# A change to a kernel

A Trainium2 kernel in Tile. Each change is traced through the code before it is run; then its result is given, and at the end why.

## The inputs

From the reference program:

~~~python
D_MODEL = 1024
BATCH = 1
SEQ = 256
DEPTH = 2
N_MIXERS = 4
HEAD_DIM = 64
N_HEADS_GROUP = D_MODEL // (N_MIXERS * HEAD_DIM)
GROUP_WIDTH = N_HEADS_GROUP * HEAD_DIM
MIX_WIDTH = N_MIXERS * GROUP_WIDTH
Q_BLK = 128
GRID_W = 64
NA_ROWS = 8
NA_COLS = 16
DIFF_QK_DIM = HEAD_DIM // 2
DIL_PATTERNS = ((128, 1), (512, 4), (2048, 16))
MLA_Q_RANK = D_MODEL // 4
MLA_KV_RANK = D_MODEL // 8
MLA_NOPE = HEAD_DIM
MLA_ROPE = HEAD_DIM // 2
MLA_V = HEAD_DIM
ROPE_THETA = 10000.0
T5_BUCKETS = 32
T5_MAX_DIST = 1024
T5_HEADS = 2 * N_HEADS_GROUP
D_FF = ((8 * D_MODEL + 3 * 256 - 1) // (3 * 256)) * 256
IN_WIDTH = 9 * GROUP_WIDTH + MLA_Q_RANK + MLA_KV_RANK + MLA_ROPE
EPS = 1e-6
SB_HEADS = D_MODEL // HEAD_DIM
SW_Q_HEADS = D_MODEL // HEAD_DIM
SW_KV_HEADS = max(1, SW_Q_HEADS // 8)
SW_GROUP = SW_Q_HEADS // SW_KV_HEADS
SW_IN = (SW_Q_HEADS + 2 * SW_KV_HEADS) * HEAD_DIM
WINDOW = 128
BLOCK = 128
ROPE_THETA_2 = 500000.0
ROT_DIM = HEAD_DIM // 4
N_MIXERS_2 = 2
def setup_inputs(seed=0):
    out = dict(first_inputs(seed))
    for name, value in second_inputs(seed + 1).items():
        if name != "x":
            out[name + "_2"] = value
    return out
def setup_inputs(seed=0):
    import zlib
    import numpy as np
    out = dict(_drawn_inputs(seed))
    spreads = {}
    factors = {'na_rpb': 3.742,
     'mla_q_norm': 8.0,
     'mla_kv_norm': 5.839,
     'norm_gains_2': 2.668,
     'sw_q_gain_2': 8.0,
     'sw_k_gain_2': 8.0,
     'sw_sinks_2': 125.171}
    for name, (base, spread) in spreads.items():
        noise = np.random.default_rng([zlib.crc32(name.encode()), seed]).standard_normal(out[name].shape)
        drawn = base * np.exp(spread * noise) if base else spread * noise
        out[name] = __import__('jax').numpy.asarray(drawn.astype(out[name].dtype))
    for name, factor in factors.items():
        out[name] = (out[name] * factor).astype(out[name].dtype)
    return out
~~~

## The kernel

This version passes the check below. Parts that the changes do not touch are left out, as marked.

~~~python
import math
from contextlib import ExitStack
import numpy as np
import concourse.bass as bass
import concourse.tile as tile
from concourse import mybir
from concourse._compat import with_exitstack
F32 = mybir.dt.float32
F32R = mybir.dt.float32r
BF16 = mybir.dt.bfloat16
I32 = mybir.dt.int32
AF = mybir.ActivationFunctionType
ALU = mybir.AluOpType
PSUM = bass.MemoryType.PSUM
D = 1024
# ... lines 16 to 19 left out
EPS = 1e-6
# ... lines 21 to 23 left out
def weight_units():
    units = []
    def add(key, name, idx, k0, nk, c0, nc):
        units.append((key, name, idx, k0, nk, c0, nc))
    def ffn(tag, gate, up, down):
        def dn(f):
            add((tag, "d", f), down[0], down[1], f, 1, 0, D)
        for part, (name, idx, c) in (("g", gate), ("u", up)):
            for j in range(2):
                add((tag, part, "head", j), name, idx, 4 * j, 4, c, 256)
        for f in range(2, NF):
            add((tag, "g", f), gate[0], gate[1], 0, 8, gate[2] + f * 128, 128)
            if f == 3:
                dn(0)
            add((tag, "u", f), up[0], up[1], 0, 8, up[2] + f * 128, 128)
            if f >= 3:
# ... lines 40 to 47 stand in the diff
            else:
                c = qc if part == "q" else kc
                for j in range(2):
                    add((tag, part, j), name, idx, 0, 8, c + 128 * j, 128)
# ... lines 52 to 62 stand in the diff
    for i in range(DEPTH):
        n = "ffn_w_gate_up_2"
# ... lines 65 to 71 stand in the diff
            for g in (4, 0, 1, 2, 3):
                for j in range(2):
                    add((("sw", g), j), "sw_w_in_2", (0,), 4 * j, 4, 256 * g, 256)
            for k in range(8):
                add((("swo",), k), "sw_w_out_2", (0,), k, 1, 0, D)
        ffn(("ffn2", i, 1), (n, (i, 1), 0), (n, (i, 1), DFF), ("ffn_w_down_2", (i, 1)))
    return units
# ... lines 79 to 96 left out
R_SU = R_MK + 256
# ... lines 98 to 127 left out
def t5_buckets():
    rel = np.arange(-255, 256)
    n = np.abs(rel)
    large = 8 + (np.log(np.maximum(n, 1) / 8) / math.log(128) * 8).astype(np.int64)
    return np.where(rel > 0, 16, 0) + np.where(n < 8, n, np.minimum(large, 15))
def two_pi_parts():
    parts, rest = [], 2 * math.pi
    for _ in range(4):
        m, e = math.frexp(rest)
        part = math.ldexp(math.floor(m * 256), e - 8)
        parts.append(part)
        rest -= part
    parts.append(float(np.float32(rest)))
    return parts
@with_exitstack
def kernel_body(ctx: ExitStack, tc: tile.TileContext, x_in, wst, gains, rows, pos, rpb, t5, cst_in, out):
    nc = tc.nc
    PE, ACT, DVE, POOL = nc.tensor, nc.scalar, nc.vector, nc.gpsimd
    pc = ctx.enter_context(tc.tile_pool(name="const", bufs=1))
    wk = ctx.enter_context(tc.tile_pool(name="work", bufs=2))
    pp = ctx.enter_context(tc.tile_pool(name="psum", bufs=4, space=PSUM))
    units = weight_units()
    chunks = []
    at = 0
    slot = []
    for c0 in range(0, len(units), UNITS_PER_CHUNK):
        group = units[c0:c0 + UNITS_PER_CHUNK]
# ... lines 155 to 157 left out
            o += u[4] * u[6]
        chunks.append((at, o))
        at += 128 * o
    index = {u[0]: n for n, u in enumerate(units)}
# ... lines 162 to 167 stand in the diff
        t = wk.tile([128, n], F32, name="raw", tag="raw", bufs=RAW_BUFS)
        nc.sync.dma_start(out=t, in_=wst[off:off + 128 * n].rearrange("(p n) -> p n", p=128))
        raw[c] = t
    def split_piece(n):
        ch, o, w = slot[n]
        while done["load"] <= min(ch + RAW_BUFS - 1, len(chunks) - 1):
            load_chunk(done["load"])
            done["load"] += 1
        hi = wk.tile([128, w], F32R, name="wh", tag="wh", bufs=W_BUFS)
        lo = wk.tile([128, w], F32R, name="wl", tag="wl", bufs=W_BUFS)
        src = raw[ch][:, o:o + w]
        ACT.activation(out=hi, in_=src, func=AF.Copy)
        DVE.tensor_tensor(out=lo, in0=src, in1=hi.bitcast(F32), op=ALU.subtract)
        split[n] = (hi, lo)
        if n + 1 == len(slot) or slot[n + 1][0] != ch:
            del raw[ch]
    def ahead(n):
        while done["split"] <= min(n, len(units) - 1):
            split_piece(done["split"])
            done["split"] += 1
    def unit(key):
# ... lines 189 to 204 stand in the diff
    identb = pc.tile([128, 128], BF16, name="identb")
    bias_d = pc.tile([128, 4, 384], F32, name="bias_d")
    bias_c = pc.tile([128, 4, 384], F32, name="bias_c")
# ... lines 208 to 230 stand in the diff
        while gain_n[0] <= min(n, 10):
            t = wk.tile([128, D], F32, name="gb", tag="gb", bufs=2)
            POOL.dma_start(out=t, in_=gains[gain_n[0]:gain_n[0] + 1, :].broadcast_to([128, D]))
            gain_t[gain_n[0]] = t
            gain_n[0] += 1
    def x_rstd(i):
        ss = small(2, "ss")
        for j in range(2):
# ... lines 239 to 247 stand in the diff
        for j in range(2):
            xn = wk.tile([128, 512], F32, name="xn", tag="p", bufs=3)
            sl = slice(j * 512, (j + 1) * 512)
            DVE.scalar_tensor_tensor(out=xn, in0=x[:, i, sl], scalar=r, in1=gain_t[n][:, sl], op0=ALU.mult, op1=ALU.mult)
# ... lines 252 to 263 left out
    def finish(i, banks, scale, nxt):
        for j in range(2):
            residual(i, j, banks[i][j], scale)
        if nxt == 4:
            r = x_rstd(i)
            for j in range(2):
                sl = slice(j * 512, (j + 1) * 512)
                DVE.scalar_tensor_tensor(out=x[:, i, sl], in0=x[:, i, sl], scalar=r, in1=gain_t[4][:, sl], op0=ALU.mult, op1=ALU.mult)
            nxt = 5
        if nxt is not None:
            norm_pre(nxt, i)
        else:
            for j in range(2):
                sl = slice(j * 512, (j + 1) * 512)
                nc.sync.dma_start(out=out[0, i * 128:(i + 1) * 128, sl], in_=x[:, i, sl])
    def residual(i, j, ps, scale=None):
        sl = slice(j * 512, (j + 1) * 512)
        if scale is None:
            DVE.tensor_tensor(out=x[:, i, sl], in0=ps, in1=x[:, i, sl], op=ALU.add)
        else:
            DVE.scalar_tensor_tensor(out=x[:, i, sl], in0=ps, scalar=scale, in1=x[:, i, sl], op0=ALU.mult, op1=ALU.add)
    def mm3(ps, lh, ll, rh, rl, first, last):
        PE.matmul(ps, lhsT=lh, rhs=rh, start=first, stop=False)
        PE.matmul(ps, lhsT=ll, rhs=rh, start=False, stop=False)
        PE.matmul(ps, lhsT=lh, rhs=rl, start=False, stop=last)
    def gemm_a(key, ps):
        wh, wl = unit(key)
        for k in range(8):
            sl = slice(k * 128, (k + 1) * 128)
            mm3(ps, wh[:, sl], wl[:, sl], hh[:, :, k, :], hl[:, :, k, :], k == 0, k == 7)
            if k == 3:
                yield
        free(key)
        yield
    def gemm_b(keys, outs, n, nk, tiles=(0, 1)):
        for i in tiles:
            for u, key in enumerate(keys):
                wh, wl = unit(key)
                for kk in range(nk):
                    k = u * nk + kk
                    sl = slice(kk * n, (kk + 1) * n)
                    mm3(outs[i], hh[:, i, k, :], hl[:, i, k, :], wh[:, sl], wl[:, sl], k == 0, k == 7)
# ... lines 306 to 340 stand in the diff
    def act_tiles():
        return (wk.tile([128, 256], F32R, name="ah", tag="ah", bufs=8),
                wk.tile([128, 256], F32R, name="al", tag="al", bufs=8))
    def drain(gen):
        for _ in gen:
            pass
    def ffn(tag, scale, nxt):
        if tag == ("ffn", 0):
            load_hank(1)
        acts = {}
        heads = [gbank("gu") for _ in range(2)]
        for i in range(2):
            for part, c in (("g", 0), ("u", 256)):
# ... lines 354 to 359 stand in the diff
            ACT.activation(out=sg, in_=heads[i][:, 0:256], func=AF.Silu)
            DVE.tensor_tensor(out=sg, in0=heads[i][:, 256:512], in1=sg, op=ALU.mult)
            sgs.append(sg)
        order = [(tag, "d", f) for f in range(NF)]
        down = rows_steps(order, lambda c: acts.get(c), scale, nxt)
        def steps(n):
            for _ in range(n):
                next(down, None)
        for f in range(2, NF):
            ps = gbank("gu")
            drain(gemm_a((tag, "g", f), ps[:, 0:256]))
            if f == 2:
# ... lines 372 to 375 left out
                for g in range(2):
                    acts[g] = act_tiles()
                    hilo(pt[:, g * 256:(g + 1) * 256], *acts[g])
# ... lines 379 to 385 left out
            DVE.tensor_tensor(out=sg, in0=ps[:, 256:512], in1=sg, op=ALU.mult)
            acts[f] = act_tiles()
            hilo(sg, *acts[f])
            if 3 <= f < NF - 1:
# ... lines 390 to 425 stand in the diff
                                     scalar=1e30 if start is None else start,
                                     op0=ALU.add, op1=ALU.min, accum_out=mn[:, b:b + 1])
            ACT.activation(out=p[:, sl], in_=t[:, sl], func=AF.Exp, scale=-1.0, bias=mn[:, b:b + 1],
                           accum_out=sm[:, b:b + 1])
    HALVES = (slice(0, 256), slice(256, 512))
    def transposed_p(p, n):
        ps = gbank("pT")
        return ps
    na_t, hanks = {}, {}
    def load_hank(l):
        hanks[l] = []
        for h in range(4):
            t = wk.tile([128, 6, 64], F32, name="hank", tag="cat", bufs=4)
            for rl in range(2):
                POOL.dma_start(out=t[(1 - rl) * 64:(2 - rl) * 64],
                               in_=bass.AP(rpb.tensor, rpb.offset + ((l * 4 + h) * 15 + 5 - rl) * 127,
# ... lines 442 to 452 left out
    def first_attention(l, nxt):
        marks = {}
        vt, qt, kt = {}, {}, {}
# ... lines 456 to 461 stand in the diff
                    yield from gemm_a((("mix", l, m), part, j), ps[:, j * 256:(j + 1) * 256])
                t = wk.tile([128, 2, 256], F32, name="qk", tag="qk", bufs=6)
# ... lines 464 to 478 stand in the diff
        def all_fill():
            yield from qkv_fill(1, 32.0 ** -0.5)
            yield from qkv_fill(0, 0.125)
            yield from qkv_fill(2, 0.125)
            yield from out_fill()
        fill = Filler(all_fill())
# ... lines 485 to 488 left out
        def low(i):
            ps = dbank("low")
            for u, key in enumerate(lows):
                wh, wl = unit(key)
                for kk in range(2):
                    k = 2 * u + kk
                    sl = slice(kk * 416, (kk + 1) * 416)
                    mm3(ps[:, 0:416], hh[:, i, k, :], hl[:, i, k, :], wh[:, sl], wl[:, sl], k == 0, k == 7)
                if i == 1:
                    free(key)
            ss = small(2, "ss")
            jk = wk.tile([128, 512], F32, name="junk", tag="t", bufs=3)
# ... lines 501 to 509 stand in the diff
            DVE.scalar_tensor_tensor(out=c[:, 256:384], in0=ps[:, 256:384], scalar=r[:, 1:2],
                                     in1=row[:, R_MK + 128 * l:R_MK + 128 * (l + 1)], op0=ALU.mult, op1=ALU.mult)
            kc = wk.tile([128, 4, 96], F32, name="kcat", tag="cat", bufs=4)
            t = wk.tile([128, 2, 2, 16], F32, name="rt", tag="rt2", bufs=1)
            src = ps[:, 384:416].rearrange("p (a b) -> p a b", a=2)
            for j in range(2):
                cs = cst[:, C_RK + 32 * i + 16 * j:C_RK + 32 * i + 16 * j + 16].unsqueeze(1).to_broadcast([128, 2, 16])
                DVE.tensor_tensor(out=t[:, j], in0=src, in1=cs, op=ALU.mult)
            def four(ap):
                return ap.unsqueeze(1).to_broadcast([128, 4, 16])
            POOL.tensor_tensor(out=kc[:, :, 64:80], in0=four(t[:, 0, 0, :]), in1=four(t[:, 1, 1, :]), op=ALU.subtract)
            POOL.tensor_tensor(out=kc[:, :, 80:96], in0=four(t[:, 0, 1, :]), in1=four(t[:, 1, 0, :]), op=ALU.add)
            kcat.append(kc)
# ... lines 523 to 528 left out
        def up(i):
            ps = dbank("uq")
            wh, wl = unit((("uq", l), 0))
            for k in range(2):
                sl = slice(k * 384, (k + 1) * 384)
                mm3(ps[:, 0:384], cqh[:, i, k, :], cql[:, i, k, :], wh[:, sl], wl[:, sl], k == 0, k == 1)
            p2 = dbank("ukv")
            vh, vl = unit((("ukv", l), 0))
            mm3(p2, cqh[:, i, 2, :], cql[:, i, 2, :], vh, vl, True, True)
            if i == 1:
                free((("uq", l), 0))
                free((("ukv", l), 0))
            q3 = ps[:, 0:384].rearrange("p (h d) -> p h d", h=4)
            qc = wk.tile([128, 4, 96], F32, name="qcat", tag="cat", bufs=4)
            ACT.activation(out=qc[:, :, 0:64], in_=q3[:, :, 0:64], func=AF.Copy, scale=96.0 ** -0.5)
            t = wk.tile([128, 2, 4, 2, 16], F32, name="rtq", tag="rtq", bufs=1)
            for j in range(2):
                cs = cst[:, C_RQ + 32 * i + 16 * j:C_RQ + 32 * i + 16 * j + 16]
                cs = cs.unsqueeze(1).unsqueeze(1).to_broadcast([128, 4, 2, 16])
                DVE.tensor_tensor(out=t[:, j], in0=q3[:, :, 64:96].rearrange("p h (a b) -> p h a b", a=2), in1=cs, op=ALU.mult)
            POOL.tensor_tensor(out=qc[:, :, 64:80], in0=t[:, 0, :, 0, :], in1=t[:, 1, :, 1, :], op=ALU.subtract)
            POOL.tensor_tensor(out=qc[:, :, 80:96], in0=t[:, 0, :, 1, :], in1=t[:, 1, :, 0, :], op=ALU.add)
            k3 = p2.rearrange("p (h d) -> p h d", h=4)
            ACT.activation(out=kcat[i][:, :, 0:64], in_=k3[:, :, 0:64], func=AF.Copy)
            DVE.tensor_copy(out=v3[:, i].rearrange("p (h d) -> p h d", h=4), in_=k3[:, :, 64:128])
            qcat.append(qc)
        def cat_t(cat, store, hp):
            ps = gbank("tp")
            for h in range(2):
                for i in range(2):
                    o = (2 * h + i) * 128
                    PE.transpose(ps[0:96, o:o + 128], cat[i][:, 2 * hp + h, :], ident)
            t = wk.tile([128, 2, 256], F32, name="qk", tag="qk", bufs=6)
# ... lines 562 to 568 stand in the diff
        up(0)
        low_t(1, c1)
        fill(2)
        up(1)
        if l == 0:
            prepare_more()
        fill(3)
        for hp in range(2):
            cat_t(qcat, qt, hp)
            cat_t(kcat, kt, hp)
            fill(1)
        vt[3] = v3
        state = {}
        def scores(m, h, c=None):
            ps = gbank("s")
            for i in range(2):
                if m == 3:
                    q, k, pr = qt[3, h // 2][:, h % 2], kt[3, h // 2][:, h % 2], slice(0, 96)
                elif c is None:
                    q, k, pr = qt[m][:, h // 2], kt[m][:, h // 2], slice((h % 2) * 64, (h % 2) * 64 + 64)
                else:
                    o = (h % 2) * 64 + 32 * c
                    q, k, pr = qt[m][:, h // 2], kt[m][:, h // 2], slice(o, o + 32)
                PE.matmul(ps[:, i * 256:(i + 1) * 256], lhsT=q[pr, i * 128:(i + 1) * 128], rhs=k[pr, :], start=True, stop=True)
            p = wk.tile([128, 512], F32, name="p", tag="p", bufs=3)
            mn, sm, rc = small(2, "mn"), small(2, "sm"), small(2, "rc")
            if m == 3:
                DVE.tensor_reduce(out=mn, in_=ps.rearrange("p (a b) -> p a b", a=2), axis=mybir.AxisListType.X, op=ALU.max)
                DVE.tensor_scalar(out=mn, in0=mn, scalar1=-1.0, scalar2=None, op0=ALU.mult)
# ... lines 598 to 620 left out
        def plain_head(m, h):
# ... lines 622 to 631 left out
            def s3():
# ... lines 633 to 637 left out
                for kk in range(2):
                    PE.matmul(ps[o:o + 64, 0:256], lhsT=vt[m][:, kk, h * 64:(h + 1) * 64], rhs=pt[:, kk * 256:(kk + 1) * 256],
                              start=kk == 0, stop=kk == 1)
                if h % 2 == 1:
                    a = act_tiles()
                    hilo(ps[:, 0:256], *a)
                    mix[base + h // 2] = a
            return s1, s2, s3
        def diff_head(h):
            def s1():
                fill.until(("qkv", 1))
                p0, r0 = scores(1, h, 0)
                for i in range(2):
                    DVE.tensor_scalar(out=p0[:, HALVES[i]], in0=p0[:, HALVES[i]], scalar1=r0[:, i:i + 1], scalar2=None, op0=ALU.mult)
                fill()
                p1, r1 = scores(1, h, 1)
                DVE.tensor_scalar(out=r1, in0=r1, scalar1=lam[:, l:l + 1], scalar2=-1.0, op0=ALU.mult, op1=ALU.mult)
                for i in range(2):
                    DVE.scalar_tensor_tensor(out=p0[:, HALVES[i]], in0=p1[:, HALVES[i]], scalar=r1[:, i:i + 1],
                                             in1=p0[:, HALVES[i]], op0=ALU.mult, op1=ALU.add)
# ... lines 658 to 660 left out
            def s3():
                pt = state.pop((1, h))
                if h == 0:
                    state[1, "o"] = dbank("o1")
                ps = state[1, "o"]
                for i in range(2):
                    for kk in range(2):
                        PE.matmul(ps[:, i * 256 + h * 64:i * 256 + (h + 1) * 64],
                                  lhsT=pt[:, (kk * 2 + i) * 128:(kk * 2 + i + 1) * 128],
                                  rhs=vt[1][:, kk, h * 64:(h + 1) * 64], start=kk == 0, stop=kk == 1)
                if h == 3:
                    sq = wk.tile([128, 512], F32, name="sq", tag="t", bufs=3)
# ... lines 673 to 680 stand in the diff
                                      in1=r.unsqueeze(2).to_broadcast([128, 8, 64]), op=ALU.mult)
                    POOL.tensor_tensor(out=on3, in0=on3, in1=row[:, R_SU + 64 * l:R_SU + 64 * (l + 1)].unsqueeze(1).to_broadcast([128, 8, 64]),
                                       op=ALU.mult)
                    state[1, "on"] = on
            return s1, s2, s3
        def diff_out():
# ... lines 687 to 691 left out
            for j in range(2):
                a = act_tiles()
                hilo(ps[:, j * 256:(j + 1) * 256], *a)
                mix[2 + j] = a
        def nothing():
            pass
        tasks = [plain_head(3, h) for h in range(4)] + [diff_head(h) for h in range(4)]
        tasks += [plain_head(0, h) for h in range(2)]
        last = plain_head(0, 1)
        s1, s2, s3 = tasks[-1]
        def s3b():
            s3()
# ... lines 704 to 710 stand in the diff
        mix = [None] * 8
        ACT.preload_act_table_set("natural_log_exp_and_others")
        def group(g):
            ps = dbank("v")
            keys = [(("sb", g), "v", j) for j in range(2)]
            gen = gemm_b(keys, [ps[:, 0:256], ps[:, 256:512]], 256, 4)
            yield next(gen)
            yield next(gen)
            if g == 0:
                yield "tile0"
            yield from gen
            t = wk.tile([128, 2, 256], F32, name="v", tag="v", bufs=3)
            ACT.activation(out=t.rearrange("p a b -> p (a b)"), in_=ps, func=AF.Copy)
            vt[g] = t
            for part, store in (("q", qt), ("k", kt)):
                ps = dbank(part)
                for j in range(2):
                    yield from gemm_a((("sb", g), part, j), ps[:, j * 256:(j + 1) * 256])
                t = wk.tile([128, 2, 256], F32, name="qk", tag="qk", bufs=6)
                ACT.activation(out=t.rearrange("p a b -> p (a b)"), in_=ps, func=AF.Copy,
                               scale=0.125 if part == "q" else 1.0)
                store[g] = t
            yield ("qkv", g)
        def out_fill():
            yield from rows_steps([(("sbo",), k) for k in range(8)], lambda c: mix[c], None, nxt)
            yield "out"
        def all_fill():
            for g in range(4):
                yield from group(g)
            yield from out_fill()
# ... lines 741 to 746 stand in the diff
            o = (h % 2) * 64
            pr = slice(o, o + 64)
            def s1():
                fill.until(("qkv", g))
                q, k = qt[g][:, h // 2], kt[g][:, h // 2]
                ps = gbank("z")
                PE.matmul(ps[:, 0:384], lhsT=identb, rhs=maskb, start=True, stop=False)
                PE.matmul(ps[:, 0:256], lhsT=k[pr, 0:128], rhs=q[pr, :], start=False, stop=False)
                PE.matmul(ps[:, 256:384], lhsT=k[pr, 128:256], rhs=q[pr, 128:256], start=False, stop=True)
                a = wk.tile([128, 384], F32, name="az", tag="t", bufs=3)
                ACT.activation(out=a, in_=ps[:, 0:384], func=AF.Abs)
                ACT.activation(out=a, in_=a, func=AF.Exp, scale=-1.0)
                ACT.activation(out=a, in_=a, func=AF.Ln, bias=1.0)
                sp = wk.tile([128, 384], F32, name="sp", tag="p", bufs=3)
                DVE.scalar_tensor_tensor(out=sp, in0=ps[:, 0:384], scalar=0.0, in1=a, op0=ALU.max, op1=ALU.add)
                state[n] = (ps, sp)
            def s2():
                ps, sp = state[n]
                nu, no = cst[:, C_NU:C_NU + 128], cst[:, C_NU:C_NU + 1].to_broadcast([128, 128])
                PE.matmul(ps[:, 0:256], lhsT=nu, rhs=sp[:, 0:256], start=False, stop=False, skip_group_check=True)
                PE.matmul(ps[:, 128:256], lhsT=no, rhs=sp[:, 256:384], start=False, stop=False, skip_group_check=True)
                PE.matmul(ps[:, 256:384], lhsT=nu, rhs=sp[:, 256:384], start=False, stop=True, skip_group_check=True)
                w = wk.tile([128, 384], F32, name="w", tag="pt", bufs=2)
                ACT.activation(out=w, in_=ps[:, 0:384], func=AF.Exp)
                state[n] = w
            def s3():
                w = state.pop(n)
                if h % 2 == 0:
                    state["o"] = gbank("o")
                ps = state["o"]
                PE.matmul(ps[pr, 0:256], lhsT=vt[g][:, 0, h * 64:(h + 1) * 64], rhs=w[:, 0:256], start=True, stop=False)
                PE.matmul(ps[pr, 128:256], lhsT=vt[g][:, 1, h * 64:(h + 1) * 64], rhs=w[:, 256:384], start=False, stop=True)
                if h % 2 == 1:
                    a = act_tiles()
# ... lines 781 to 787 stand in the diff
        mix = [None] * 8
        kT = []
        vv = []
        def normed(ps, heads, gcol, name):
            n = 2 * heads
            sq = wk.tile([128, 2, heads, 64], F32, name="sq", tag="t", bufs=3)
# ... lines 794 to 801 stand in the diff
            y3 = y.rearrange("p i h d -> p (i h) d")
            POOL.tensor_tensor(out=y3, in0=y3, in1=row[:, gcol:gcol + 64].unsqueeze(1).to_broadcast([128, n, 64]), op=ALU.mult)
            for i in range(2):
                y16 = y[:, i, :, 0:16].rearrange("p h (a b) -> p h a b", a=2)
                t = wk.tile([128, 2, heads, 2, 8], F32, name="rts", tag="rtq", bufs=1)
                for j in range(2):
                    POOL.tensor_tensor(out=t[:, j], in0=y16, in1=rope[:, i, j].unsqueeze(1).unsqueeze(1).to_broadcast([128, heads, 2, 8]), op=ALU.mult)
                POOL.tensor_tensor(out=y[:, i, :, 0:8], in0=t[:, 0, :, 0, :], in1=t[:, 1, :, 1, :], op=ALU.subtract)
                POOL.tensor_tensor(out=y[:, i, :, 8:16], in0=t[:, 0, :, 1, :], in1=t[:, 1, :, 0, :], op=ALU.add)
            return y
        def transposed(y):
# ... lines 813 to 817 left out
            t = wk.tile([128, 2, 256], F32, name="qk", tag="qk", bufs=6)
            ACT.activation(out=t.rearrange("p a b -> p (a b)"), in_=ps, func=AF.Copy)
            return t
        def kv_fill():
            ps = dbank("kv")
            gen = gemm_b([(("sw", 4), j) for j in range(2)], [ps[:, 0:256], ps[:, 256:512]], 256, 4)
            yield next(gen)
            yield next(gen)
            yield "tile0"
            yield from gen
            ps3 = ps.rearrange("p (i c) -> p i c", i=2)
            v = wk.tile([128, 2, 128], F32, name="v", tag="v", bufs=3)
            ACT.activation(out=v, in_=ps3[:, :, 128:256], func=AF.Copy)
# ... lines 831 to 833 left out
            POOL.tensor_copy(out=k4.rearrange("p i (h c) d -> p (i h) c d", c=2),
                             in_=y.rearrange("p i h d -> p (i h) d").unsqueeze(2).to_broadcast([128, 4, 2, 64]))
            kT.append(k4)
        def q_fill(g):
            ps = dbank("q")
            yield from gemm_b([(("sw", g), j) for j in range(2)], [ps[:, 0:256], ps[:, 256:512]], 256, 4)
            qn[g] = normed(ps.rearrange("p (i h d) -> p i h d", i=2, h=4), 4, R_QG, "q")
            yield ("q", g)
        def out_fill():
            yield
            yield
            yield from rows_steps([(("swo",), k) for k in range(8)], lambda c: mix[c], None, nxt)
            yield "out"
        def all_fill():
            yield from kv_fill()
            for g in range(4):
                yield from q_fill(g)
            yield from out_fill()
        def q_ready(g):
            if g < 4 and g not in qT:
                fill.until(("q", g))
                qT[g] = transposed(qn.pop(g))
# ... lines 856 to 861 stand in the diff
        state = {}
        WID = (slice(0, 256), slice(256, 384))
        def head(n):
            g, h = divmod(n, 4)
            o = (h % 2) * 64
            pr = slice(o, o + 64)
            kv = n // 8
            def s1():
                q_ready(g)
                q, k = qT[g][:, h // 2], kT[0][:, kv]
                ps = gbank("s")
                PE.matmul(ps[:, 0:256], lhsT=q[pr, 128:256], rhs=k[pr, :], start=True, stop=True)
                PE.matmul(ps[:, 256:384], lhsT=q[pr, 0:128], rhs=k[pr, 0:128], start=True, stop=True)
                t = wk.tile([128, 384], F32, name="t", tag="t", bufs=3)
                p = wk.tile([128, 384], F32, name="p", tag="p", bufs=3)
                mn, sm, rc, es = small(2, "mn"), small(2, "sm"), small(2, "rc"), small(2, "es")
                softmax_rows(ps, WID, t, mn, p, sm, [cst[:, C_SW:C_SW + 256], cst[:, C_SW + 256:C_SW + 384]],
                             start=nsink[:, n:n + 1])
                ACT.activation(out=es, in_=mn, func=AF.Exp, bias=row[:, R_SI + n:R_SI + n + 1])
                DVE.tensor_tensor(out=sm, in0=sm, in1=es, op=ALU.add)
                DVE.reciprocal(out=rc, in_=sm)
                for b in range(2):
                    DVE.tensor_scalar(out=p[:, WID[b]], in0=p[:, WID[b]], scalar1=rc[:, b:b + 1], scalar2=None, op0=ALU.mult)
                state[n] = p
                if h == 3:
                    q_ready(g + 1)
            def s2():
                p = state[n]
                ps = gbank("pT")
                for c, src in enumerate((256, 0, 128)):
                    PE.transpose(ps[:, c * 128:(c + 1) * 128], p[:, src:src + 128], ident)
                pt = wk.tile([128, 384], F32, name="pt", tag="pt", bufs=2)
                ACT.activation(out=pt, in_=ps[:, 0:384], func=AF.Copy)
                state[n] = pt
            def s3():
                pt = state.pop(n)
                if h % 2 == 0:
                    state["o"] = gbank("o")
                ps = state["o"]
                v = vv[0]
                PE.matmul(ps[pr, 0:256], lhsT=v[:, 0, kv * 64:kv * 64 + 64], rhs=pt[:, 0:256], start=True, stop=False)
                PE.matmul(ps[pr, 128:256], lhsT=v[:, 1, kv * 64:kv * 64 + 64], rhs=pt[:, 256:384], start=False, stop=True)
                if h % 2 == 1:
                    a = act_tiles()
# ... lines 906 to 912 stand in the diff
        for h in range(4):
            t = wk.tile([128, 384], F32, name="hank", tag="t", bufs=3)
            POOL.dma_start(out=t, in_=bass.AP(t5.tensor, t5.offset + (h0 + h) * 511, [[1, 128], [1, 384]]))
            ps = gbank("flip")
            PE.matmul(ps[:, 0:384], lhsT=flip, rhs=t, start=True, stop=True)
            if add is None:
                ACT.activation(out=dst[:, h], in_=ps[:, 0:384], func=AF.Copy)
# ... lines 920 to 926 stand in the diff
        ACT.dma_start(out=cst, in_=cst_in[:, 0:C_END])
        POOL.dma_start(out=row, in_=rows.broadcast_to([128, R_END]))
        load_hank(0)
        ahead(3)
# ... lines 931 to 934 left out
    def prepare_more():
        pi = pc.tile([128, 2], I32, name="pi")
        POOL.dma_start(out=pi, in_=pos)
        extra = []
        for c in (C_LC, C_SB):
            t = wk.tile([128, 384], F32, name="extra", tag="p", bufs=3)
            POOL.dma_start(out=t, in_=cst_in[:, c:c + 384])
# ... lines 942 to 944 left out
        DVE.tensor_copy(out=maskb, in_=extra[1])
        DVE.tensor_copy(out=identb, in_=ident)
        DVE.tensor_scalar(out=nsink, in0=row[:, R_SI:R_SI + 16], scalar1=-1.0, scalar2=None, op0=ALU.mult)
        DVE.tensor_scalar(out=row[:, R_QG:R_QG + 64], in0=row[:, R_QG:R_QG + 64], scalar1=0.125, scalar2=None, op0=ALU.mult)
        for l in range(DEPTH):
            li = 0.8 - 0.6 * math.exp(-0.3 * l)
            v = row[:, R_LA + 128 * l:R_LA + 128 * (l + 1)].rearrange("p (a b d) -> p a b d", a=2, b=2)
            pr = pc.tile([128, 2, 32], F32, name=f"lp{l}")
            DVE.tensor_tensor(out=pr, in0=v[:, :, 0, :], in1=v[:, :, 1, :], op=ALU.mult)
            s2 = pc.tile([128, 2], F32, name=f"ls{l}")
# ... lines 955 to 958 left out
            sl = slice(R_SU + 64 * l, R_SU + 64 * (l + 1))
            DVE.tensor_scalar(out=row[:, sl], in0=row[:, sl], scalar1=1.0 - li, scalar2=None, op0=ALU.mult)
        pf = pc.tile([128, 2], F32, name="pf")
        DVE.tensor_copy(out=pf, in_=pi)
# ... lines 963 to 966 left out
        magic = 1.5 * 2.0 ** 23
# ... lines 968 to 989 left out
        for n, (f, args, nxt) in enumerate(stages[:STAGES]):
            f(*args, nxt if n + 1 < STAGES else None)
def layout(inputs):
    a = {k: np.asarray(v) for k, v in inputs.items()}
    parts = []
# ... lines 995 to 997 left out
        for _, name, idx, k0, nk, c, n in us[c0:c0 + UNITS_PER_CHUNK]:
            w = a[name][idx][k0 * 128:(k0 + nk) * 128, c:c + n]
            cols.append(w.reshape(nk, 128, n).transpose(1, 0, 2).reshape(128, nk * n))
        parts.append(np.concatenate(cols, axis=1).reshape(-1))
# ... lines 1002 to 1034 left out
~~~

## The check

Each version is built for the chip and then run in the instruction-level simulator with its race detector on. The run must end, and the outputs must be finite and agree with the reference within bounds. A version can fail by a data race, a semaphore race, a deadlock, NaN or inf, wrong values, a read of memory that it has not written, or a refusal by the build. The simulator fills memory that was never written with NaN and refuses most reads of bytes that still belong to an earlier tile. Tile gives a tile its slot at its first write; tiles of one tag take their slots in the order in which the code first writes them, while other ready work may be reordered; a deadlock over slots is found when the kernel is built.

## Change 1, to the kernel above

~~~diff
--- before.py
+++ after.py
@@ -40,8 +40,8 @@
                 dn(f - 2)
         dn(NF - 2)
         dn(NF - 1)
-    def qkv(tag, name, idx, qc, kc, vc, first):
-        for part in first:
+    def qkv(tag, name, idx, qc, kc, vc, parts="vqk"):
+        for part in parts:
             if part == "v":
                 for j in range(2):
                     add((tag, "v", j), name, idx, 4 * j, 4, vc, 256)
@@ -52,11 +52,13 @@
     for l in range(DEPTH):
         for j in range(4):
             add((("low", l), j), "w_in", (l,), 2 * j, 2, 2304, 416)
-        add((("uq", l), 0), "w_uq", (l,), 0, 2, 0, 384)
-        add((("ukv", l), 0), "w_ukv", (l,), 0, 1, 0, 512)
-        for m in (1, 0, 2):
-            b = 768 * m
-            qkv(("mix", l, m), "w_in", (l,), b, b + 256, b + 512, "qkv")
+        for m, parts in ((1, "v"), (None, ""), (1, "qk"), (0, "vqk"), (2, "vqk")):
+            if m is None:
+                add((("uq", l), 0), "w_uq", (l,), 0, 2, 0, 384)
+                add((("ukv", l), 0), "w_ukv", (l,), 0, 1, 0, 512)
+            else:
+                b = 768 * m
+                qkv(("mix", l, m), "w_in", (l,), b, b + 256, b + 512, parts)
         for k in (6, 7, 2, 3, 0, 1, 4, 5):
             add((("wo", l), k), "w_o", (l,), k, 1, 0, D)
         ffn(("ffn", l), ("w_gate", (l,), 0), ("w_up", (l,), 0), ("w_down", (l,)))
@@ -65,7 +67,7 @@
         ffn(("ffn2", i, 0), (n, (i, 0), 0), (n, (i, 0), DFF), ("ffn_w_down_2", (i, 0)))
         if i == 0:
             for g in range(4):
-                qkv(("sb", g), "sb_w_in_2", (0,), 256 * g, D + 256 * g, 2 * D + 256 * g, "vqk")
+                qkv(("sb", g), "sb_w_in_2", (0,), 256 * g, D + 256 * g, 2 * D + 256 * g)
             for k in range(8):
                 add((("sbo",), k), "sb_w_out_2", (0,), k, 1, 0, D)
         else:
@@ -162,6 +164,7 @@
     raw = {}
     split = {}
     done = {"load": 0, "split": 0}
+    held = [False]
     RAW_BUFS, W_BUFS, LIVE = 3, 7, 6
     def load_chunk(c):
         off, n = chunks[c]
@@ -189,16 +192,18 @@
         n = index[key]
         ahead(n)
         return split[n]
+    def pump(n=99):
+        while n and not held[0] and len(split) < LIVE and done["split"] < len(units):
+            ahead(done["split"])
+            n -= 1
     def free(key):
         del split[index[key]]
-        while len(split) < LIVE and done["split"] < len(units):
-            ahead(done["split"])
+        pump()
     cst = pc.tile([128, C_END], F32, name="cst")
     row = pc.tile([128, R_END], F32, name="row")
     x = pc.tile([128, 2, D], F32, name="x")
     hh = pc.tile([128, 2, 8, 128], F32R, name="hh")
     hl = pc.tile([128, 2, 8, 128], F32R, name="hl")
-    mhalf = pc.tile([128, 8], F32, name="mhalf")
     ident = cst[:, C_ID:C_ID + 128]
     flip = cst[:, C_FL:C_FL + 128]
     maskb = pc.tile([128, 384], BF16, name="maskb")
@@ -208,23 +213,29 @@
     lam = pc.tile([128, 2], F32, name="lam")
     rope = pc.tile([128, 2, 2, 8], F32, name="rope")
     def small(w, name):
-        return wk.tile([128, w], F32, name=name, tag=name, bufs=4)
+        return wk.tile([128, w], F32, name=name, tag=name, bufs=3)
     def gbank(name):
         return pp.tile([128, 512], F32, name=name, tag="g", bufs=4)
     def dbank(name):
         return pp.tile([128, 512], F32, name=name, tag="d", bufs=4)
     def bc(ap, shape):
         return ap.to_broadcast(shape)
-    def rstd_of(v, w):
-        y = small(8, "ry")
-        POOL.tensor_tensor(out=y[:, :w], in0=v, in1=mhalf[:, :w], op=ALU.pow)
-        t = small(8, "rt")
-        DVE.tensor_tensor(out=t[:, :w], in0=y[:, :w], in1=y[:, :w], op=ALU.mult)
-        DVE.tensor_tensor(out=t[:, :w], in0=t[:, :w], in1=v, op=ALU.mult)
-        DVE.tensor_scalar(out=t[:, :w], in0=t[:, :w], scalar1=-0.5, scalar2=1.5, op0=ALU.mult, op1=ALU.add)
-        z = small(8, "rz")
-        DVE.tensor_tensor(out=z[:, :w], in0=y[:, :w], in1=t[:, :w], op=ALU.mult)
-        return z[:, :w]
+    def rsqrt(v, w, div, name):
+        h, i, y = small(8, "rh"), wk.tile([128, 8], I32, name="ri", tag="ri", bufs=2), small(8, name)
+        h, i, y = h[:, :w], i[:, :w], y[:, :w]
+        magic = 0x5F3759DF + (int(round(math.log2(div))) // 2 << 23)
+        DVE.tensor_scalar(out=i, in0=v.bitcast(I32), scalar1=1, scalar2=None, op0=ALU.logical_shift_right)
+        DVE.tensor_scalar(out=y.bitcast(I32), in0=i, scalar1=-1.0, scalar2=float(magic), op0=ALU.mult, op1=ALU.add)
+        DVE.tensor_scalar(out=h, in0=v, scalar1=-0.5 / div, scalar2=None, op0=ALU.mult)
+        t = small(8, "rt")[:, :w]
+        for _ in range(3):
+            if w == 1:
+                DVE.scalar_tensor_tensor(out=t, in0=y, scalar=h, in1=y, op0=ALU.mult, op1=ALU.mult)
+            else:
+                DVE.tensor_tensor(out=t, in0=y, in1=y, op=ALU.mult)
+                DVE.tensor_tensor(out=t, in0=t, in1=h, op=ALU.mult)
+            DVE.scalar_tensor_tensor(out=y, in0=t, scalar=1.5, in1=y, op0=ALU.add, op1=ALU.mult)
+        return y
     gain_t = {}
     gain_n = [0]
     def gains_to(n):
@@ -239,9 +250,8 @@
             jk = wk.tile([128, 512], F32, name="junk", tag="t", bufs=3)
             ACT.activation(out=jk, in_=x[:, i, j * 512:(j + 1) * 512], func=AF.Square, accum_out=ss[:, j:j + 1])
         v = small(1, "sv")
-        DVE.tensor_tensor(out=v, in0=ss[:, 0:1], in1=ss[:, 1:2], op=ALU.add)
-        DVE.tensor_scalar(out=v, in0=v, scalar1=1.0 / D, scalar2=EPS, op0=ALU.mult, op1=ALU.add)
-        return rstd_of(v, 1)
+        DVE.tensor_scalar(out=v, in0=ss[:, 0:1], scalar1=ss[:, 1:2], scalar2=EPS * D, op0=ALU.add, op1=ALU.add)
+        return rsqrt(v, 1, D, "rx")
     xns = {}
     def norm_pre(n, i):
         r = x_rstd(i)
@@ -306,35 +316,46 @@
                 if i == 1:
                     free(key)
                 yield
-    def rows_product(key, ah, al, banks, tiles=(0, 1), first=False, last=False):
+    def rows_product(key, ah, al, banks, i, first=False, last=False, halves=(0, 1)):
         wh, wl = unit(key)
-        for i in tiles:
-            tk = slice(i * 128, (i + 1) * 128)
-            for j in range(2):
-                sl = slice(j * 512, (j + 1) * 512)
-                mm3(banks[i][j], ah[:, tk], al[:, tk], wh[:, sl], wl[:, sl], first, last)
-        if 1 in tiles:
+        tk = slice(i * 128, (i + 1) * 128)
+        for j in halves:
+            sl = slice(j * 512, (j + 1) * 512)
+            mm3(banks[i][j], ah[:, tk], al[:, tk], wh[:, sl], wl[:, sl], first, last)
+        if i == 1 and 1 in halves:
             free(key)
+    SKEW = 5
     def rows_steps(keys, acts, scale, nxt):
         banks = [[dbank("o") for _ in range(2)] for _ in range(2)]
         n = len(keys)
-        for c in range(n - 3):
+        def ready(c):
             while acts(c) is None:
+                yield "wait"
+        for c in range(n - SKEW):
+            yield from ready(c)
+            for i in range(2):
+                rows_product(keys[c], *acts(c), banks, i, first=c == 0)
                 yield
-            for i in range(2):
-                rows_product(keys[c], *acts(c), banks, (i,), first=c == 0)
-                yield
-        for i in range(2):
-            for c in range(n - 3, n):
-                while acts(c) is None:
-                    yield
-                rows_product(keys[c], *acts(c), banks, (i,), last=c == n - 1)
-                yield
-            if i == 0:
-                finish(0, banks, scale, nxt)
+        for c in range(n - SKEW, n - 1):
+            yield from ready(c)
+            rows_product(keys[c], *acts(c), banks, 0)
+            yield
+        rows_product(keys[n - SKEW], *acts(n - SKEW), banks, 1)
+        yield
+        yield from ready(n - 1)
+        rows_product(keys[n - 1], *acts(n - 1), banks, 0, last=True)
+        yield
+        held[0] = True
+        finish(0, banks, scale, nxt)
+        for c in range(n - SKEW + 1, n - 2):
+            rows_product(keys[c], *acts(c), banks, 1)
+        for j in range(2):
+            for c in (n - 2, n - 1):
+                rows_product(keys[c], *acts(c), banks, 1, last=c == n - 1, halves=(j,))
         if nxt is not None:
             norm_post(0)
         finish(1, banks, scale, nxt)
+        held[0] = False
     def hilo(src, hi, lo):
         ACT.activation(out=hi, in_=src, func=AF.Copy)
         DVE.tensor_tensor(out=lo, in0=src, in1=hi.bitcast(F32), op=ALU.subtract)
@@ -354,6 +375,7 @@
                 drain(gemm_b([(tag, part, "head", j) for j in range(2)], {i: heads[i][:, c:c + 256]}, 256, 4, (i,)))
             if i == 0:
                 norm_post(1)
+                pump()
         sgs = []
         for i in range(2):
             sg = wk.tile([128, 256], F32, name="sg", tag="sg", bufs=2)
@@ -390,36 +412,41 @@
                 steps(2)
                 acts.pop(f - 4, None)
         drain(down)
-    def pipeline(tasks, fill, after=None):
+    def pipeline(tasks, fill, rate, lag=1):
         n = len(tasks)
-        for t in range(n + 2):
+        fill.rate = rate
+        for t in range(n + 2 * lag):
             if t < n:
                 tasks[t][0]()
             fill()
-            if 0 <= t - 1 < n:
-                tasks[t - 1][1]()
+            if 0 <= t - lag < n:
+                tasks[t - lag][1]()
             fill()
-            if 0 <= t - 2 < n:
-                tasks[t - 2][2]()
+            if 0 <= t - 2 * lag < n:
+                tasks[t - 2 * lag][2]()
             fill()
     class Filler:
         def __init__(self, gen):
             self.gen = gen
             self.seen = set()
+            self.credit = 0.0
+            self.rate = 1.0
         def step(self):
-            try:
-                v = next(self.gen)
-                if v is not None:
-                    self.seen.add(v)
-                return True
-            except StopIteration:
-                return False
-        def __call__(self, n=1):
-            for _ in range(n):
-                self.step()
+            v = next(self.gen, "end")
+            if v == "end":
+                return None
+            if v is not None:
+                self.seen.add(v)
+            return v != "wait"
+        def __call__(self, n=None):
+            self.credit = min(self.credit + (self.rate if n is None else n), 3.0)
+            while self.credit >= 1.0:
+                self.credit -= 1.0
+                if not self.step():
+                    break
         def until(self, mark):
             while mark not in self.seen:
-                assert self.step(), mark
+                assert self.step() is not None, mark
     def softmax_rows(ps, widths, t, mn, p, sm, bias, start=None):
         for b, (sl, bb) in enumerate(zip(widths, bias)):
             DVE.tensor_tensor_reduce(out=t[:, sl], in0=ps[:, sl], in1=bb, scale=-1.0,
@@ -456,6 +483,11 @@
         mix = {k: None for k in range(8)}
         na = na_t[l]
         def qkv_fill(m, scale):
+            ps = dbank("v")
+            yield from gemm_b([(("mix", l, m), "v", j) for j in range(2)], [ps[:, 0:256], ps[:, 256:512]], 256, 4)
+            t = wk.tile([128, 2, 256], F32, name="v", tag="v", bufs=3)
+            ACT.activation(out=t.rearrange("p a b -> p (a b)"), in_=ps, func=AF.Copy)
+            vt[m] = t
             for part, store in (("q", qt), ("k", kt)):
                 ps = dbank(part)
                 for j in range(2):
@@ -464,15 +496,10 @@
                 ACT.activation(out=t.rearrange("p a b -> p (a b)"), in_=ps, func=AF.Copy,
                                scale=scale if part == "q" else 1.0)
                 store[m] = t
-            ps = dbank("v")
-            yield from gemm_b([(("mix", l, m), "v", j) for j in range(2)], [ps[:, 0:256], ps[:, 256:512]], 256, 4)
-            t = wk.tile([128, 2, 256], F32, name="v", tag="v", bufs=3)
-            ACT.activation(out=t.rearrange("p a b -> p (a b)"), in_=ps, func=AF.Copy)
-            vt[m] = t
             yield ("qkv", m)
         def out_fill():
             while mix[2] is None:
-                yield
+                yield "wait"
             order = (6, 7, 2, 3, 0, 1, 4, 5)
             yield from rows_steps([(("wo", l), k) for k in order], lambda c: mix[order[c]], None, nxt)
             yield "out"
@@ -501,9 +528,9 @@
             ACT.activation(out=jk[:, 0:256], in_=ps[:, 0:256], func=AF.Square, accum_out=ss[:, 0:1])
             ACT.activation(out=jk[:, 256:384], in_=ps[:, 256:384], func=AF.Square, accum_out=ss[:, 1:2])
             v = small(2, "sw")
-            DVE.tensor_scalar(out=v[:, 0:1], in0=ss[:, 0:1], scalar1=1.0 / 256, scalar2=EPS, op0=ALU.mult, op1=ALU.add)
-            DVE.tensor_scalar(out=v[:, 1:2], in0=ss[:, 1:2], scalar1=1.0 / 128, scalar2=EPS, op0=ALU.mult, op1=ALU.add)
-            r = rstd_of(v, 2)
+            DVE.tensor_scalar(out=v[:, 0:1], in0=ss[:, 0:1], scalar1=EPS * 256, scalar2=None, op0=ALU.add)
+            DVE.tensor_scalar(out=v[:, 1:2], in0=ss[:, 1:2], scalar1=2.0, scalar2=EPS * 256, op0=ALU.mult, op1=ALU.add)
+            r = rsqrt(v, 2, 256, "rl")
             c = wk.tile([128, 384], F32, name="cqn", tag="p", bufs=3)
             DVE.scalar_tensor_tensor(out=c[:, 0:256], in0=ps[:, 0:256], scalar=r[:, 0:1],
                                      in1=row[:, R_MQ + 256 * l:R_MQ + 256 * (l + 1)], op0=ALU.mult, op1=ALU.mult)
@@ -562,7 +589,9 @@
             ACT.activation(out=t[0:96].rearrange("p a b -> p (a b)"), in_=ps[0:96, :], func=AF.Copy)
             store[3, hp] = t
         c0 = low(0)
+        fill(2)
         norm_post(1)
+        pump()
         c1 = low(1)
         low_t(0, c0)
         fill(2)
@@ -673,8 +702,8 @@
                     ACT.activation(out=sq, in_=ps, func=AF.Square)
                     ss = small(8, "ss8")
                     DVE.tensor_reduce(out=ss, in_=sq.rearrange("p (a d) -> p a d", d=64), axis=mybir.AxisListType.X, op=ALU.add)
-                    DVE.tensor_scalar(out=ss, in0=ss, scalar1=1.0 / 64, scalar2=EPS, op0=ALU.mult, op1=ALU.add)
-                    r = rstd_of(ss, 8)
+                    DVE.tensor_scalar(out=ss, in0=ss, scalar1=EPS * 64, scalar2=None, op0=ALU.add)
+                    r = rsqrt(ss, 8, 64, "r8")
                     on = wk.tile([128, 512], F32, name="on", tag="p", bufs=3)
                     on3 = on.rearrange("p (a d) -> p a d", d=64)
                     DVE.tensor_tensor(out=on3, in0=ps.rearrange("p (a d) -> p a d", d=64),
@@ -704,7 +733,7 @@
             diff_out()
         tasks[-1] = (s1, s2, s3b)
         tasks += [plain_head(0, h) for h in range(2, 4)] + [plain_head(2, h) for h in range(4)]
-        pipeline(tasks, fill)
+        pipeline(tasks, fill, 0.7)
         fill.until("out")
     def stick(nxt):
         vt, qt, kt = {}, {}, {}
@@ -741,6 +770,7 @@
         fill = Filler(all_fill())
         fill.until("tile0")
         norm_post(1)
+        pump()
         state = {}
         def head(n):
             g, h = divmod(n, 4)
@@ -781,7 +811,7 @@
                     hilo(ps[:, 0:256], *a)
                     mix[n // 2] = a
             return s1, s2, s3
-        pipeline([head(n) for n in range(16)], fill)
+        pipeline([head(n) for n in range(16)], fill, 0.87)
         fill.until("out")
     def window(nxt):
         qT, qn = {}, {}
@@ -794,8 +824,8 @@
             ACT.activation(out=sq, in_=ps, func=AF.Square)
             ss = small(8, "ss8")
             DVE.tensor_reduce(out=ss[:, 0:n], in_=sq.rearrange("p i h d -> p (i h) d"), axis=mybir.AxisListType.X, op=ALU.add)
-            DVE.tensor_scalar(out=ss[:, 0:n], in0=ss[:, 0:n], scalar1=1.0 / 64, scalar2=EPS, op0=ALU.mult, op1=ALU.add)
-            r = rstd_of(ss[:, 0:n], n)
+            DVE.tensor_scalar(out=ss[:, 0:n], in0=ss[:, 0:n], scalar1=EPS * 64, scalar2=None, op0=ALU.add)
+            r = rsqrt(ss[:, 0:n], n, 64, "r8")
             y = wk.tile([128, 2, heads, 64], F32, name="qn", tag="p", bufs=3)
             for i in range(2):
                 DVE.tensor_tensor(out=y[:, i], in0=ps[:, i], in1=r[:, i * heads:(i + 1) * heads].unsqueeze(2).to_broadcast([128, heads, 64]), op=ALU.mult)
@@ -856,6 +886,7 @@
         fill = Filler(all_fill())
         fill.until("tile0")
         norm_post(1)
+        pump()
         fill.until(("q", 1))
         kT[0] = transposed(kT[0])
         q_ready(0)
@@ -906,7 +937,7 @@
                     hilo(ps[:, 0:256], *a)
                     mix[n // 2] = a
             return s1, s2, s3
-        pipeline([head(n) for n in range(16)], fill)
+        pipeline([head(n) for n in range(16)], fill, 0.35)
         fill.until("out")
     nsink = pc.tile([128, 16], F32, name="nsink")
     def toeplitz(dst, h0, add):
@@ -920,7 +951,6 @@
             else:
                 DVE.tensor_tensor(out=dst[:, h], in0=ps[:, 0:384], in1=add, op=ALU.add)
     def prepare():
-        DVE.memset(mhalf, -0.5)
         nc.sync.dma_start(out=x[:, 0], in_=x_in[0, 0:128, :])
         ACT.dma_start(out=x[:, 1], in_=x_in[0, 128:256, :])
         gains_to(1)
~~~

### Trace

1. Hunks in order.
- `weight_units`: the order inside `qkv` becomes v, q, k, and mixer 1's v units move before `uq`/`ukv`.
- `held`, `pump`, `free`: prefetch of splits (tags `wh`, `wl`, 7 slots).
- `small` goes from 4 to 3 slots. `mhalf` and `rstd_of` go; `rsqrt` adds tags `rh`, `ri`, `rx`, `rl`, `r8`.
- `x_rstd`, `low`, `diff_head`, `normed`: sums are kept unscaled and the divisor is passed.
- `rows_product` and `rows_steps`: `SKEW = 5`, over four `dbank("o")`.
- `pump()` after each `norm_post(1)` in the four stage types.
- `pipeline` and `Filler`: rate, credit, "wait".
- `first_attention`: v is filled first, and `fill(2)` precedes `norm_post(1)`.
- `prepare`: the memset of `mhalf` goes.

2. Is the unit order the same on both sides? `layout` cuts chunks from `us`, whose seven-field entries match `weight_units`; the kernel indexes by `index = {u[0]: n ...}`. Widths per unit are unchanged. The moved units are 1024 wide (v), 768 and 512, and runs of 1024-wide units already occur, so no larger chunk is expected; UNITS_PER_CHUNK is left out.

3. Does execution follow that order? `low(0)` needs low 0 to 3. `fill(2)` gives credit 2, so `gemm_b` takes i=0 with v0 and then v1. Six splits are live, since lows are freed only at i=1. `low(1)` frees the four lows; the next `fill(2)` takes i=1 and frees v0 and v1. `up(0)` then asks for `uq`, `ukv`, next in order. The third `fill(2)` ends the generator, copies v, and runs q0. At most 6 of 7 slots are held here.

4. Does the early `fill(2)` read `hh` too soon? Its matmuls use `hh[:, i, k, :]` with i=0, the same half that `low(0)` has just read. Tile 1 is read only after `norm_post(1)`. Tag `p` at that point holds two `xn` of tile 1 and one `cqn`, three of three; the second `cqn` is written after `norm_post(1)`, as before. No new tile of that tag appears between.

5. Do the `d` banks suffice in that prologue? The v bank is open across `low(1)` and `up(0)`. `low(1)` consumes its bank inside `low`. `up(0)` adds `uq` and `ukv`. The total is v plus low plus two, four of four. These four fit the four slots, so no cycle forms over them.

6. Tiles `v` and `qk`. Mixer order is 1, 0, 2 with v before q and k. Whatever tag `v3` has (its line is left out), it is written in `up(0)`, before the first v copy. A late v tile could at most wait for mixer 3's heads, which are the first four tasks and do not read it. `qk` has 6 slots: four `cat_t` tiles plus q1 and k1; q0 waits only for scores of mixer 3, independent of q0.

7. `rows_steps` with n=8. c=0..2 do both tiles; c=3..6 tile 0; key 3 tile 1; key 7 tile 0 with `last=True`; `finish(0)`; `range(4, 6)` gives 4 and 5 on tile 1; then 6 and 7 per half. Every (c, i, j) occurs once. On banks[1] the first is c=0 with start, and the last in each half is c=7. On banks[0] the last is 7. Each bank is one tile and carries one group, so the Trainium skill's (PSUM page) warning about two open groups whose `first_mm` clears the other's bits does not apply. Freeing is at `i == 1 and 1 in halves`, so keys 6 and 7 are freed once, in the second half.

8. `rows_steps` in the ffn: D_FF is 2816, NF is 22. Two steps per f from f=3, and two more at f=3, give c=f-2; at f=18, c=16 is done. f=19 does tile 0 of 17 and 18, f=20 of 19 and 20. `acts.pop(f - 4, None)` reaches 16 at most, so 17 to 21 survive for the delayed tile 1. Could `ready` spin for ever? After f=21, `acts[21]` exists before `drain(down)`. Act slots: five pairs delayed, of 8.

9. Can the delayed down weights jam the 7 split slots? Unit order near the end is d17, g20, u20, d18, g21, u21, d19, d20, d21. With d17 and d18 held, `pump` stops at six: d17, d18, g21, u21, d19, d20. These span eight positions of the order, so a strict modulo ring would tie d20 to d17. Slots come from a free pool, and g20 and u20 have released theirs. Even if d20 waited for d17, tile 1 of d17 uses banks[1] and reads nothing of d20, so by data alone it could run first. Later d17 to d21 plus one prefetched unit is six.

10. `held`: between True and False there is no yield, so no other code sees it set. `unit` still splits on demand, and `pump()` after `norm_post(1)` resumes. No stall of the Python loop.

11. `Filler`: "end" gives None, "wait" gives False. `until` could loop on "wait" for ever. `("qkv", m)` marks all precede `out_fill`, and `fill.until("out")` follows the pipeline, when every `mix` entry is set. `credit` falls by one per turn or the loop breaks, so it ends.

12. `rsqrt` algebra. The magic adds 5, 4 or 3 to the exponent for 1024, 256, 64: factors 32, 16, 8, the square roots. `h` is -0.5·v/div, so y·(1.5 + h·y²) is Newton's step on v/div; three steps from a guess of a few per cent reach fp32 accuracy. `low`: 2·ss + 256·EPS over 256 equals ss/128 + EPS. The fp32 ALU rounds integers beyond 2^24 (VectorE page of the Trainium skill), here by about 64 to 128 of 2^23 mantissa steps: harmless to a first guess.

13. Operand legality. Is the shift sound? Input and output are int32 and the amount is 1, in the raw-bit mode where the Trainium skill (page on DVE scalar operands) calls logical shifts exact; how the builder encodes the Python 1 is not shown. `scalar=h` at w==1 is `[128, 1]` fp32, and `scalar1=ss[:, 1:2]` likewise. Every operand starts at partition 0, so no two-quadrant inputs. `y` is fully written by the bitcast `tensor_scalar` over `:w` before being read, and only `:w` is read.

14. Three slots for `small`. In `window` mn, sm, rc and es die inside `s1`. In `diff_head` r0 is used before the second `scores`. Plain heads' use of rc is partly left out; with lag 1, at most three heads are open, which three slots still hold. Space: new tags are 17 slots against 12, less `mhalf` and one slot from each of about eight other tags, so no growth.

15. Weighing. No cycle, missing write or wrong accumulation was found. The riskiest new access is the delayed tile 1 of the last five down units, closed by `acts.pop(f - 4, None)` stopping at 16 and by `LIVE = 6` under seven slots. The remaining doubt is the integer shift's immediate and the unseen lines. The forecast is a pass.

Verdict before the run: it passes the check (chance of passing: 81 in 100).

### Result

The version passed the check.

## Why change 1 passed

A near version deadlocked:

~~~text
DeadlockException: Deadlock detected!
Tile wh_291 (needed by I-293, InstActivation from kernel.py::180) is waiting for a slot of tag 'wh' (without tag= or offset=, a tile's tag is its name) of pool 'work' (bufs=7); all of that tag's slots are held by wh_104, wh_108, wh_114, wh_118, wh_265, wh_269, wh_275.
Tile raw_340 (needed by I-341, InstDMACopy from kernel.py::170) is waiting for a slot of tag 'raw' (without tag= or offset=, a tile's tag is its name) of pool 'work' (bufs=3); all of that tag's slots are held by raw_112, raw_263, raw_273.
If the tiles on a line above must be live at the same time, raise bufs= for their tag or give some of them another tag.
[cut]
~~~

From that version to this one:

~~~diff
--- before.py
+++ after.py
@@ -41,6 +41,6 @@
         dn(NF - 2)
         dn(NF - 1)
-    def qkv(tag, name, idx, qc, kc, vc, first):
-        for part in first:
+    def qkv(tag, name, idx, qc, kc, vc, parts="vqk"):
+        for part in parts:
             if part == "v":
                 for j in range(2):
@@ -53,9 +53,11 @@
         for j in range(4):
             add((("low", l), j), "w_in", (l,), 2 * j, 2, 2304, 416)
-        add((("uq", l), 0), "w_uq", (l,), 0, 2, 0, 384)
-        add((("ukv", l), 0), "w_ukv", (l,), 0, 1, 0, 512)
-        for m in (1, 0, 2):
-            b = 768 * m
-            qkv(("mix", l, m), "w_in", (l,), b, b + 256, b + 512, "vqk")
+        for m, parts in ((1, "v"), (None, ""), (1, "qk"), (0, "vqk"), (2, "vqk")):
+            if m is None:
+                add((("uq", l), 0), "w_uq", (l,), 0, 2, 0, 384)
+                add((("ukv", l), 0), "w_ukv", (l,), 0, 1, 0, 512)
+            else:
+                b = 768 * m
+                qkv(("mix", l, m), "w_in", (l,), b, b + 256, b + 512, parts)
         for k in (6, 7, 2, 3, 0, 1, 4, 5):
             add((("wo", l), k), "w_o", (l,), k, 1, 0, D)
@@ -66,5 +68,5 @@
         if i == 0:
             for g in range(4):
-                qkv(("sb", g), "sb_w_in_2", (0,), 256 * g, D + 256 * g, 2 * D + 256 * g, "vqk")
+                qkv(("sb", g), "sb_w_in_2", (0,), 256 * g, D + 256 * g, 2 * D + 256 * g)
             for k in range(8):
                 add((("sbo",), k), "sb_w_out_2", (0,), k, 1, 0, D)
~~~

The tightest place is the new `fill(2)` between `c0 = low(0)` and `norm_post(1)`. `free(key)` in `low` runs only at `i == 1`, so all four low weights stay split while the filler asks for mixer 1's v units. `unit` calls `ahead(n)`, which splits every earlier unit too and does not test `LIVE`.

Here the loop `((1, "v"), (None, ""), (1, "qk"), ...)` puts v0 and v1 straight after the lows: 4 + 2 = 6 splits, under `W_BUFS` = 7. `uq` and `ukv` are split as `low(1)` frees lows.

The near version has `uq` and `ukv` before mixer 1, so reaching v1 takes 4 + 2 + 2 = 8 splits. The message shows seven held `wh` tiles and an eighth, `wh_291`, waiting. Likely `wh_104` to `wh_118` are the lows from `ahead(3)`, the next three are `uq`, `ukv` and v0, and `wh_291` is v1. The first release comes from `low(1)`, written after the v1 product; the message is cut before any further link of the cycle. `raw_340` also waits, with three raw chunks held.

The deciding rule comes from the message and the code: tiles live together must fit the slots of their tag. The build found the deadlock, so nothing reached a chip.

The trace in hindsight. Step 3 decided it: "At most 6 of 7 slots are held here" recounts correctly, though the rival order's 8 was not set beside it. Step 15 is false in ranking the delayed down units riskiest and in closing on "`LIVE = 6` under seven slots": `LIVE` bounds only `pump`, and the near version has the same `LIVE` and seven slots yet needed 8. The prologue order was the tight access.

Steps 8 and 9 recount: the two-tile products stop at c=16 by f=18, and the six live units span eight positions. "it could run first" in step 9 was a guess. Steps 2, 6, 13 and 14 leaned partly on left-out lines or builder behaviour; the pass settles the build doubts on chunks and the shift, not the chip.

To carry over. When a change consumes prefetched units earlier, count every unit that in-order splitting forces live up to the newest one requested, against the tag's slots. A prefetch limit such as `LIVE` does not bound on-demand splits.
